# A change to a kernel

A Trainium2 kernel in raw Bass. Each change is traced through the code before it is run; then its result is given, and at the end why.

## The inputs

From the reference program:

~~~python
D_MODEL = 2048
BATCH = 1
SEQ = 256
DEPTH = 1
DEC_BATCH = 8
DEC_SEQ = 8
PAST_LEN = 256
PAGE_SIZE = 128
HEAD_DIM = 128
NSA_HEADS = 8
NSA_KV_HEADS = 2
NSA_GROUP = NSA_HEADS // NSA_KV_HEADS
CMP_LEN = 32
CMP_STRIDE = 16
SEL_BLOCK = 64
SEL_TOP_N = 16
WINDOW = 512
FORCE_BONUS = 1.0e4
MOBA_HEADS = 4
MOBA_BLOCK = 256
MOBA_TOP_K = 3
MEM_HEADS = 4
N_MEM = 256
NSA_Q_BLOCK = 64
MOBA_Q_BLOCK = 32
NSA_WIDTH = NSA_HEADS * HEAD_DIM
NSA_KV_WIDTH = NSA_KV_HEADS * HEAD_DIM
MOBA_WIDTH = MOBA_HEADS * HEAD_DIM
MEM_WIDTH = MEM_HEADS * HEAD_DIM
N_BRANCH = 3
IN_SPLITS = (NSA_WIDTH, 2 * NSA_KV_WIDTH, 2 * NSA_KV_WIDTH, 2 * NSA_KV_WIDTH, 3 * NSA_HEADS, NSA_WIDTH,
             MOBA_WIDTH, 2 * MOBA_WIDTH, MOBA_WIDTH, MEM_WIDTH, MEM_WIDTH, N_BRANCH * D_MODEL)
IN_WIDTH = sum(IN_SPLITS)
RMS_EPS = 1e-6
NEG_INF = -1e30
kernel_name = 'hybrid_nsa_moba_memory_step'
_drawn_inputs = setup_inputs
def setup_inputs(seed: int = 0) -> dict:
    key = jax.random.key(seed)
    ks = jax.random.split(key, 24)
    f32 = jnp.float32
    n_pages = PAST_LEN // PAGE_SIZE
    n_pool = (5 * DEC_BATCH * n_pages + 3) // 4
    win_rows = min(WINDOW, PAST_LEN)
    def nrm(k, shape, scale):
        return jax.random.normal(k, shape, f32) * scale
    page_table = jax.random.permutation(ks[0], n_pool)[:DEC_BATCH * n_pages].reshape(DEC_BATCH, n_pages).astype(jnp.int32)
    return {
        'x_prompt': nrm(ks[1], (BATCH, SEQ, D_MODEL), 1.0),
        'x_sample': nrm(ks[2], (DEC_BATCH, DEC_SEQ, D_MODEL), 1.0),
        'cache_cmp_kv': nrm(ks[3], (DEPTH, n_pool, PAGE_SIZE, 2, NSA_KV_HEADS, HEAD_DIM), 1.0),
        'cache_sel_kv': nrm(ks[4], (DEPTH, n_pool, PAGE_SIZE, 2, NSA_KV_HEADS, HEAD_DIM), 1.0),
        'cache_moba_kv': nrm(ks[5], (DEPTH, n_pool, PAGE_SIZE, 2, MOBA_HEADS, HEAD_DIM), 1.0),
        'cache_win_kv': nrm(ks[6], (DEPTH, DEC_BATCH, win_rows, 2, NSA_KV_HEADS, HEAD_DIM), 1.0),
        'cache_mem_kv': nrm(ks[7], (DEPTH, DEC_BATCH, N_MEM, 2, MEM_HEADS, HEAD_DIM), 1.0),
        'page_table': page_table,
        'mem_prompt': nrm(ks[8], (BATCH, N_MEM, D_MODEL), 1.0),
        'norm_g': 1.0 + nrm(ks[9], (DEPTH, D_MODEL), 0.1),
        'w_in': nrm(ks[10], (DEPTH, D_MODEL, IN_WIDTH), D_MODEL ** -0.5),
        'phi_pos': nrm(ks[11], (DEPTH, 2, CMP_LEN, HEAD_DIM), 0.1),
        'phi_w1': nrm(ks[12], (DEPTH, 2, CMP_LEN, HEAD_DIM, HEAD_DIM), (CMP_LEN * HEAD_DIM) ** -0.5),
        'phi_w2': nrm(ks[13], (DEPTH, 2, HEAD_DIM, HEAD_DIM), HEAD_DIM ** -0.5),
        'mem_norm_g': 1.0 + nrm(ks[14], (DEPTH, D_MODEL), 0.1),
        'w_mem_kv': nrm(ks[15], (DEPTH, D_MODEL, 2 * MEM_WIDTH), D_MODEL ** -0.5),
        'w_br_nsa': nrm(ks[16], (DEPTH, NSA_WIDTH, D_MODEL), NSA_WIDTH ** -0.5),
        'w_br_moba': nrm(ks[17], (DEPTH, MOBA_WIDTH, D_MODEL), MOBA_WIDTH ** -0.5),
        'w_br_mem': nrm(ks[18], (DEPTH, MEM_WIDTH, D_MODEL), MEM_WIDTH ** -0.5),
        'w_out': nrm(ks[19], (DEPTH, D_MODEL, D_MODEL), D_MODEL ** -0.5),
        'final_norm_g': 1.0 + nrm(ks[20], (D_MODEL,), 0.1),
    }
def setup_inputs(seed=0):
    import zlib
    import numpy as np
    out = dict(_drawn_inputs(seed))
    spreads = {}
    factors = {'phi_pos': 5.805}
    for name, (base, spread) in spreads.items():
        noise = np.random.default_rng([zlib.crc32(name.encode()), seed]).standard_normal(out[name].shape)
        drawn = base * np.exp(spread * noise) if base else spread * noise
        out[name] = jnp.asarray(drawn.astype(out[name].dtype))
    for name, factor in factors.items():
        out[name] = (out[name] * factor).astype(out[name].dtype)
    return out
~~~

## The kernel

This version passes the check below. Parts that the changes do not touch are left out, as marked.

~~~python
import numpy as np
import concourse.bass as bass
from concourse import mybir
from contextlib import ExitStack
P = 128
D_MODEL, SEQ, DEC_BATCH, DEC_SEQ, PAST, PAGE = 2048, 256, 8, 8, 256, 128
HD, NSA_H, GROUPS, MOBA_H, MEM_H, N_MEM = 128, 8, 2, 4, 4, 256
REP = NSA_H // GROUPS
CMP_LEN, CMP_STRIDE = 32, 16
N_CMP = SEQ // CMP_STRIDE - 1
EPS = 1e-6
NEG = -1e30
KB = D_MODEL // P
N_SMP = DEC_BATCH * DEC_SEQ
TOK = SEQ + N_SMP
HEADS = NSA_H + MOBA_H + MEM_H
PAGES = PAST // PAGE
KEYS_S = PAST + DEC_SEQ
SEQS = DEC_BATCH + 1
# ... lines 20 to 23 left out
J_K, J_MEM, J_CMP, J_Q, J_PHI, J_V, J_Z, J_G0, J_MRG, J_OUT, J_END = 0, 4, 8, 10, 16, 20, 24, 32, 40, 64, 72
NGP = 32
# ... lines 26 to 32 left out
class Chain:
# ... lines 34 to 41 left out
    def add(self, ins):
# ... lines 43 to 47 left out
    def link(self, ins):
        self.wait(self.add(ins))
    def settle(self):
        self.n, self.at = self.n + self.at, 0
def build(nc, A):
    ctx = ExitStack()
    with ctx:
# ... lines 55 to 64 left out
        def fixed(name, shape, dt=f32):
            t = at(name, shape, dt, top[0])
            top[0] += -(-4 * int(np.prod(shape[1:])) // 32) * 32
            return t
        raw = fixed("raw", [P, 2, KB, P])
        w_hi = fixed("w_hi", [P, 2, KB, P], f32r)
        w_lo = fixed("w_lo", [P, 2, KB, P], f32r)
        h_hi = fixed("h_hi", [P, KB, TOK], f32r)
        h_lo = fixed("h_lo", [P, KB, TOK], f32r)
        ident = fixed("ident", [P, P])
# ... lines 75 to 77 left out
        dist = fixed("dist", [P, 2 * SEQ])
        mask_cmp = fixed("mask_cmp", [P, 2, CMP_STRIDE])
# ... lines 80 to 92 left out
        kc = fixed("kc", [P, SEQS * GROUPS, N_CMP])
# ... lines 94 to 96 left out
        Z_, O_, Q_, K_, V_, G_ = F, F + 20480, F + 40960, F + 61440, F + 81920, F + 94208
# ... lines 98 to 106 left out
        q_t = at("q_t", [P, HEADS, TOK], f32, Q_)
        kv_t = at("kv_t", [P, 16, TOK], f32, K_)
# ... lines 109 to 118 left out
        o_t = at("o_t", [P, HEADS, TOK], f32, O_)
# ... lines 120 to 125 left out
        p_sel = fixed("p_sel", [P, 384])
# ... lines 127 to 131 left out
        pt_x = fixed("pt_x", [P, 2, SEQ])
        vc_g = fixed("vc_g", [P, P])
        z_tmp = fixed("z_tmp", [P, TOK])
        p_c = at("p_c", [P, 2, P], f32, Z_ + 15 * 4 * TOK)
# ... lines 136 to 139 left out
        o_rows = fixed("o_rows", [P, 3, P])
# ... lines 141 to 145 left out
        vs_sel = fixed("vs_sel", [P, 2, 2 * P])
        vs_win = fixed("vs_win", [P, 2, 2 * P])
        vs_moba = fixed("vs_moba", [P, 2, 4 * P])
        vs_mem = fixed("vs_mem", [P, 2, 4 * P])
        assert top[0] <= G_
        top[0] = G_
# ... lines 152 to 159 stand in the diff
        vs_new = fixed("vs_new", [P, 8 * P])
        ptb = [fixed(f"ptb{n}", [P, 3, P]) for n in range(2)]
        top[0] = used_up
        oz = fixed("oz", [P, 2, TOK])
        g12 = fixed("g12", [P, 2, 2, TOK])
# ... lines 165 to 174 left out
        bank = [ctx.enter_context(nc.psum_tensor(f"bank{n}", [P, 512], f32)) for n in range(8)]
        W, (S0, S1, S2, P0, P1, OB) = bank[:2], bank[2:]
# ... lines 177 to 180 left out
        raw_ready, hi_ready, lo_ready, mm_done, w_free = [two(n) for n in ("raw_ready", "hi_ready", "lo_ready", "mm_done", "w_free")]
# ... lines 182 to 184 left out
        v_hi_rdy, v_lo_rdy = sem("v_hi_rdy"), sem("v_lo_rdy")
        (gains_in, ones_rdy, wg0_rdy, hi1_rdy, lo1_rdy, x_squared, m_squared, x_summed, m_summed, ss_done, rms_v, rms_r, hi_x, lo_x, hi_m, lo_m, gn_in, gn_rdy, gn_done, gn_copied,
         consts_in, g_turned, g_tanh, g_rows, pages_in, cmp_in, pos_in, own_cmp, hid_x, hid_e, hid_rdy, kc_done,
         kc_rdy, v_turned, v_rows_rdy, kv_out, gate_wr, gate_rd, vnew_wr, win_wr) = [sem(n) for n in (
# ... lines 189 to 191 left out
        (s_ready, vc_rdy, max_rdy, exp_done, p_ready, pt_ready, pt_copied, o_ready, o_copied, z_rdy, z_tanh, z_done, g0_rdy,
         smp_saved, pt_win_copied) = [sem(n) for n in ("s_ready vc_rdy max_rdy exp_done p_ready pt_ready pt_copied o_ready "
# ... lines 194 to 206 left out
        def cross_rows(i, q):
            flat = p_x[:].rearrange("p q n -> p (q n)")
# ... lines 209 to 212 left out
        def _(sp):
# ... lines 214 to 240 left out
            sp.wait_ge(mm_done[0], 2)
# ... lines 242 to 247 left out
            for u in range(2):
                sp.wait_ge(mm_done[u], J_MEM + 5)
# ... lines 250 to 256 left out
            sp.wait_ge(lo_ready[1], J_V + 1)
            for n in range(4):
                sp.dma_start(raw[:, 1, 4 * n:4 * n + 4, :].rearrange("p k c -> p (k c)"),
                             A["stream"][2 * J_V + 1, :, 4 * n * P:(4 * n + 4) * P]).then_inc(v_raw_in[n], 16)
# ... lines 261 to 272 left out
            def load_values(b):
# ... lines 274 to 279 left out
                sp.dma_start(vs_new[0:DEC_SEQ, :], vnew_dram[b * DEC_SEQ:(b + 1) * DEC_SEQ, :]).then_inc(vs_in, 16)
            for i in range(NSA_H):
                weight_tile(1, J_Z + i + 1)
                if i == NSA_H - 1:
                    sp.wait_ge(o_ready, NSA_H)
# ... lines 285 to 288 left out
                if i == NSA_H - 2:
                    sp.wait_ge(s_ready, 3 * NSA_H)
                    sp.wait_ge(kv_out, 32)
                    sp.wait_ge(smp_saved, 2)
# ... lines 293 to 307 left out
            for n, (k0, k1) in enumerate(OUT_PARTS):
                sp.wait_ge(y_rdy, n + 1)
                sp.dma_start(A["y_out"][k0:k1].rearrange("t p c -> p t c"), y_out[:, k0:k1, :]).then_inc(y_wr, 16)
            sp.wait_ge(y_wr, 16 * len(OUT_PARTS))
        @block.gpsimd
        def _(pool):
# ... lines 314 to 319 left out
            pool.wait_ge(mm_done[1], 4)
            pool.dma_start(pages[:], A["page_table"]).then_inc(pages_in, 16)
            for dst, name in ((w_phi2, "phi_w2"), (dist, "dist"), (mask_cmp, "mask_cmp"),
                              (vis_cmp, "vis_cmp"), (slopes, "slopes"), (ident, "ident")):
                pool.dma_start(dst[:], A[name]).then_inc(consts_in, 16)
# ... lines 325 to 328 left out
            for k in range(3):
                for h in range(NSA_H):
                    if k == 0:
                        dst = gate_smpc[h * DEC_SEQ:(h + 1) * DEC_SEQ, :]
                    else:
                        r0 = (k - 1) * 64 + h * DEC_SEQ
                        dst = gate_smp[r0:r0 + DEC_SEQ, :]
                    with nc.allow_non_contiguous_dma(reason="few gates"):
                        pool.dma_start(dst, src[k, h]).then_inc(gate_rd, 16)
            for u in range(2):
                pool.wait_ge(mm_done[u], J_MEM + 5)
            pool.dma_start(cmp_t[:, :, 2 * SEQS, :], A["phi_pos"]).then_inc(pos_in, 16)
            for u in range(2):
                pool.wait_ge(w_free[u], J_CMP + 2 + 1)
            pool.dma_start(A["mem_out"][0:4].rearrange("t p c -> p t c"), kv_t[:, 12:16, 0:N_MEM]).then_inc(kv_out, 16)
            pool.dma_start(A["kv_out"][0:12].rearrange("t p c -> p t c"), kv_t[:, 0:12, :]).then_inc(kv_out, 16)
            for u in range(2):
                pool.wait_ge(w_free[u], J_V + 1)
            nc.gpsimd.tensor_copy(q_smp[:].rearrange("p b h t -> p h b t"), q_t[:, :, SEQ:TOK].rearrange("p h (b t) -> p h b t", t=DEC_SEQ)).then_inc(smp_saved, 1)
            nc.gpsimd.tensor_copy(k_smp[:], kv_t[:, 4:12, SEQ:TOK]).then_inc(smp_saved, 1)
# ... lines 349 to 355 stand in the diff
            pool.wait_ge(s_ready, 3 * NSA_H)
            for b in range(DEC_BATCH):
                if b:
                    pool.wait_ge(bs_ready, 3 * b)
                cols = slice(b * DEC_SEQ, (b + 1) * DEC_SEQ)
                nc.gpsimd.tensor_copy(kt_nsa[:, :, PAST:KEYS_S], k_smp[:, 0:4, cols]).then_inc(b_staged, 1)
                nc.gpsimd.tensor_copy(kt_moba[:, :, PAST:KEYS_S], k_smp[:, 4:8, cols]).then_inc(b_staged, 1)
                nc.gpsimd.tensor_copy(qb_pad[:, :, 0:DEC_SEQ], q_smp[:, b, NSA_H:HEADS, :]).then_inc(b_staged, 1)
                if b == 0:
                    pool.wait_ge(o_ready, NSA_H)
                    nc.gpsimd.memset(vs_new[:], 0.0).then_inc(new_zero, 1)
            for n in range(DEC_BATCH):
                pool.wait_ge(mm_done[1], J_MRG + 2 * n + 2)
                pool.dma_start(A["win_old"][n], A["cache_win"][n]).then_inc(win_wr, 16)
            for u in range(2):
                pool.wait_ge(mm_done[u], J_OUT + 1)
# ... lines 372 to 374 left out
            with pool.Fori(0, KB // 2 - 1) as k:
                for u in range(2):
                    pool.wait_ge(w_free[u], k + (J_OUT + 2))
                    nc.gpsimd.tensor_tensor(y_sq[:, u, :], one(y_t, k * 2 + u), one(y_t, k * 2 + u), ALU.mult).then_inc(y_sums, 1)
                    pool.wait_ge(y_sums, k * 4 + (2 * u + 2))
                    nc.gpsimd.tensor_tensor(y_ss[:], y_ss[:], y_sq[:, u, :], ALU.add).then_inc(y_sums, 1)
            pool.wait_ge(w_free[0], J_END + 1)
            nc.gpsimd.tensor_tensor(y_sq[:, 0, :], y_t[:, KB - 2, :], y_t[:, KB - 2, :], ALU.mult).then_inc(y_sums, 1)
            pool.wait_ge(y_sums, 2 * KB - 2)
            nc.gpsimd.tensor_tensor(y_ss[:], y_ss[:], y_sq[:, 0, :], ALU.add).then_inc(y_sums, 1)
            pool.wait_ge(win_wr, 16 * DEC_BATCH)
            pool.wait_ge(kv_out, 32)
# ... lines 387 to 389 left out
        def _(act):
            def split_hi(u, j):
                act.wait_ge(raw_ready[u], j * 16 + 16)
                act.wait_ge(mm_done[u], j + 1)
                nc.scalar.activation(w_hi[:, u], raw[:, u], ACT.Copy).then_inc(hi_ready[u], 1)
# ... lines 395 to 397 left out
            def high_part(hi, x, gain, n, done):
                for kb in range(4 * n, 4 * n + 4):
                    nc.scalar.activation(hi[:, kb, :], x[:, kb, :], ACT.Identity, scale=gains[:, gain, kb:kb + 1]).then_inc(done, 1)
# ... lines 401 to 408 left out
            for n in range(4):
                act.wait_ge(raw1_in[n], 16)
                nc.scalar.activation(w_hi[:, 1, 4 * n:4 * n + 4], raw[:, 1, 4 * n:4 * n + 4], ACT.Copy).then_inc(hi1_rdy, 1)
# ... lines 412 to 439 left out
            def turned_v(u, n, idx, m, new):
# ... lines 441 to 445 left out
                nc.scalar.activation(v_rows[:, :, bass.ds(idx * P, P)],
                                     tb[:, 0:256].rearrange("p (n d) -> p n d", n=2), ACT.Copy).then_inc(v_rows_rdy, 1)
                if new is None:
                    act.dma_start(A["mem_out"][bass.ds(m + 4, 1)].rearrange("a p c -> p (a c)"), v_tmp[:, u, 0:N_MEM]).then_inc(v_out[u], 16)
                else:
                    act.dma_start(A["kv_out"][bass.ds(m + 12, 1)].rearrange("a p c -> p (a c)"), v_tmp[:, u, :]).then_inc(v_out[u], 16)
# ... lines 452 to 471 left out
            act.wait_ge(mm_done[1], J_V + 1)
            for n in range(4):
                act.wait_ge(v_raw_in[n], 16)
                nc.scalar.activation(w_hi[:, 1, 4 * n:4 * n + 4], raw[:, 1, 4 * n:4 * n + 4], ACT.Copy).then_inc(v_hi_rdy, 1)
            act.sem_inc(hi_ready[1], 1)
            def value_pair(k):
                for u in range(2):
                    split_hi(u, k + (J_V + 1))
                for u in range(2):
                    turned_v(u, k * 2 + (4 + u), k * 2 + u, k * 2 + u, k * 2 + u)
# ... lines 482 to 498 left out
            def sample_exps(b):
# ... lines 500 to 506 left out
                nc.scalar.activation(pb_mem[:], S2[:, 0:N_MEM], ACT.Exp, bias=nmx[:, 3:4], accum_out=sums[:, 3:4]).then_inc(bexp_done, 1)
# ... lines 508 to 517 left out
            for i in range(NSA_H):
                act.wait_ge(pt_ready, i * 3 + 2)
                nc.scalar.activation(pt_ab[:, 1, :], P1[:], ACT.Copy).then_inc(pt_win_copied, 1)
                z_tanh_tile(0, i)
                act.wait_ge(o_ready, i + 1)
                nc.scalar.activation(o_t[:, i, 0:SEQ], OB[:, 0:SEQ], ACT.Copy)
                nc.scalar.activation(o_t[:, i + NSA_H, 0:SEQ], OB[:, SEQ:2 * SEQ], ACT.Copy).then_inc(o_copied, 1)
                if i + 1 < NSA_H:
# ... lines 526 to 529 left out
            def gate0_tile(u, b):
                split_hi(u, b + (J_G0 + 1))
                act.wait_ge(w_free[u], b + (J_G0 + 2))
                nc.scalar.activation(g0_t[:, b * 2 + u, :], g0_t[:, b * 2 + u, :], ACT.Tanh, scale=0.5).then_inc(g0_rdy, 1)
            for b in range(DEC_BATCH):
                gate0_tile(0, b)
# ... lines 536 to 543 stand in the diff
                    act.wait_ge(oz_rdy, h + 1)
                    nc.scalar.activation(oz_hi[:, h, :], oz[:, h % 2, :], ACT.Copy).then_inc(oz_hi_rdy, 1)
            oz_high(0, 4)
            for k in range(KB // 2):
                for br in range(2):
                    for u in range(2):
                        split_hi(u, k * 3 + (J_MRG + br + 1))
                        act.wait_ge(w_free[u], k * 3 + (J_MRG + br + 2))
# ... lines 552 to 554 left out
                for u in range(2):
                    split_hi(u, k * 3 + (J_MRG + 3))
                    act.wait_ge(mrg_rdy, k * 2 + u + 1)
                    nc.scalar.activation(mrg_hi[:, k * 2 + u, :], bt[:, 0, :], ACT.Copy).then_inc(mrg_hi_rdy, 1)
            def gained_block(kb):
                act.wait_ge(w_free[kb % 2], kb // 2 + (J_OUT + 2))
                nc.scalar.activation(y_out[:, kb, :], y_t[:, kb, :], ACT.Identity, scale=gains[:, 2, kb:kb + 1]).then_inc(y_gained, 1)
# ... lines 562 to 571 left out
        def _(dve):
            ch = Chain(dve, dve_chain)
            def split_lo(u, j):
                dve.wait_ge(hi_ready[u], j + 1)
                nc.vector.tensor_tensor(w_lo[:, u], raw[:, u], w_hi[:, u].bitcast(f32), ALU.subtract).then_inc(lo_ready[u], 1)
            for u in range(2):
                dve.sem_inc(lo_ready[u], 1)
                dve.sem_inc(w_free[u], 1)
# ... lines 580 to 583 left out
            def root_input(n, total, v_sem):
                nc.vector.tensor_scalar(rt[:, 0, 0:n], total, 1.0 / D_MODEL, EPS, ALU.mult, ALU.add).then_inc(v_sem, 1)
# ... lines 586 to 593 left out
            def low_part(lo, x, hi, gain, n, ready, done):
                for kb in range(4 * n, 4 * n + 4):
                    dve.wait_ge(ready, kb + 1)
                    nc.vector.scalar_tensor_tensor(lo[:, kb, :], x[:, kb, :], gains[:, gain, kb:kb + 1], hi[:, kb, :].bitcast(f32),
                                                   ALU.mult, ALU.subtract).then_inc(done, 1)
            def key_tile(n, bk, j):
                dve.wait_ge(mm_done[n % 2], j + 2)
                nc.vector.tensor_tensor(kv_t[:, 4 + n, :], bk[:, 0:TOK], inv[:], ALU.mult).then_inc(w_free[n % 2], 1)
# ... lines 602 to 608 left out
            def add_quarter(sq, n, squared, summed):
                dve.wait_ge(squared, n + 1)
                nc.vector.tensor_tensor(sq[:, 0:4], sq[:, 0:4], sq[:, 4 * n:4 * n + 4], ALU.add).then_inc(summed, 1)
                dve.wait_ge(summed, n)
            def add_last(sq, total, summed):
                nc.vector.tensor_tensor(sq[:, 0:2], sq[:, 0:2], sq[:, 2:4], ALU.add).then_inc(summed, 1)
                dve.wait_ge(summed, 4)
                nc.vector.tensor_tensor(total, sq[:, 0, :], sq[:, 1, :], ALU.add).then_inc(summed, 1)
# ... lines 617 to 666 left out
            nc.vector.tensor_scalar(gate_rows[:], gate_rows[:], 0.5, 0.5, ALU.mult, ALU.add).then_inc(g_rows, 1)
# ... lines 668 to 671 left out
            for k in range(2):
                for u in range(2):
                    dve.wait_ge(mm_done[u], J_MEM + 2 + k)
                    nc.vector.tensor_tensor(kv_t[:, 12 + 2 * k + u, 0:N_MEM], ((S0, S1), W)[k][u][:, 0:N_MEM], inv_m[:], ALU.mult).then_inc(w_free[u], 1)
                    split_lo(u, J_MEM + 1 + k)
            def value_tile(u, j, m, n, scale):
                dve.wait_ge(mm_done[u], j + 2)
                dve.wait_ge(v_out[u], m * 16 + 16)
                nc.vector.tensor_tensor(v_tmp[:, u, 0:n], W[u][:, 0:n], scale[:, 0:n], ALU.mult).then_inc(w_free[u], 1)
# ... lines 681 to 684 left out
            for k in range(2):
                for u in range(2):
                    dve.wait_ge(mm_done[u], J_CMP + k + 2)
                    ch.link(nc.vector.tensor_tensor(kv_t[:, 2 * k + u, :], W[u][:, 0:TOK], inv[:], ALU.mult))
                    dve.sem_inc(w_free[u], 1)
# ... lines 690 to 694 left out
            def query_tile(u, j, slot):
                dve.wait_ge(mm_done[u], j + 2)
                nc.vector.scalar_tensor_tensor(slot, W[u][:, 0:TOK], SCALE, inv[:], ALU.mult, ALU.mult).then_inc(w_free[u], 1)
# ... lines 698 to 702 left out
            dve.wait_ge(mm_done[1], J_PHI + 1)
            nc.vector.scalar_tensor_tensor(q_t[:, 11, :], W[1][:, 0:TOK], SCALE, inv[:], ALU.mult, ALU.mult).then_inc(w_free[1], 1)
            def hidden_in(c):
                bk = (S0, S1)[c]
                ch.link(nc.vector.tensor_copy(st[:, c:c + 1], bk[:, 289:290]))
                nc.vector.tensor_scalar_add(hx[:, c, 0:270].rearrange("p (q n) -> p q n", n=N_CMP),
                                            bk[:, 1:289].rearrange("p (q n) -> p q n", n=CMP_STRIDE)[:, :, 0:N_CMP],
                                            st[:, c:c + 1]).then_inc(hid_x, 1)
            def hidden_out(c):
                dve.wait_ge(hid_e, c + 1)
                ch.link(nc.vector.tensor_scalar(he[:, c, 0:270], he[:, c, 0:270], 0.5, 0.5, ALU.mult, ALU.add))
                nc.vector.tensor_tensor(hid[:, c, :], hx[:, c, 0:270], he[:, c, 0:270], ALU.mult).then_inc(hid_rdy, 1)
            for k in range(4):
                query_tile(0, J_PHI + k, q_t[:, 12 + k, :])
                dve.wait_ge(mm_done[1], J_PHI + k + 2)
                dve.sem_inc(hi_ready[1], 1)
                dve.sem_inc(lo_ready[1], 1)
                dve.sem_inc(w_free[1], 1)
# ... lines 721 to 723 left out
            for n in range(4):
                dve.wait_ge(v_hi_rdy, n + 1)
                nc.vector.tensor_tensor(w_lo[:, 1, 4 * n:4 * n + 4], raw[:, 1, 4 * n:4 * n + 4], w_hi[:, 1, 4 * n:4 * n + 4].bitcast(f32),
                                        ALU.subtract).then_inc(v_lo_rdy, 1)
            dve.wait_ge(v_lo_rdy, 4)
# ... lines 729 to 743 stand in the diff
                ch.link(nc.vector.scalar_tensor_tensor(p_win[:], dist[:, 128:512], slope, S1[:, 0:384], ALU.mult, ALU.add))
                nc.vector.reduce_max(nmx[:, 4:5], p_win[:, 0:128], AX, negate=True)
                nc.vector.reduce_max(nmx[:, 5:6], p_win[:, 128:384], AX, negate=True).then_inc(max_rdy, 1)
                if i % REP == 0:
                    nc.vector.tensor_copy(vc_g[0:N_CMP, :], S1[0:N_CMP, 384:512]).then_inc(vc_rdy, 1)
                dve.wait_ge(s_ready, i * 3 + 3)
                if i < MOBA_H:
                    ch.link(nc.vector.scalar_tensor_tensor(p_x[:].rearrange("p q n -> p (q n)")[:, 0:384],
                                                           dist[:, 128:512], slope_x, S2[:, 0:384], ALU.mult, ALU.add))
                    nc.vector.reduce_max(nmx[:, 6:7], cross_rows(i, 0), AX, negate=True)
                    nc.vector.reduce_max(nmx[:, 7:8], cross_rows(i, 1), AX, negate=True).then_inc(max_rdy, 1)
                else:
                    ch.link(nc.vector.scalar_tensor_tensor(p_x[:].rearrange("p q n -> p (q n)"),
                                                           dist[:], slope_x, S2[:],
                                                           ALU.mult, ALU.add))
                    nc.vector.reduce_max(nmx[:, 6:8], p_x[:], AX, negate=True).then_inc(max_rdy, 1)
                dve.wait_ge(exp_done, i * 8 + 6)
                ch.link(nc.vector.reciprocal(rsc[:, 0:6], sums[:, 0:6]))
# ... lines 762 to 767 left out
                scale_p(p_sel[:, 128:384], 3, 1, 1).then_inc(p_ready, 1)
# ... lines 769 to 774 left out
            def sample_softmax(b):
# ... lines 776 to 787 left out
                nc.vector.tensor_copy(vs_new[32:32 + N_CMP, 0:2 * P], S2[32:32 + N_CMP, 256:512]).then_inc(bvc_rdy, 1)
                nc.vector.reduce_max(nmx[:, 3:4], S2[:, 0:N_MEM], AX, negate=True).then_inc(bmax_rdy, 1)
# ... lines 790 to 803 left out
            dve.wait_ge(kv_out, 32)
            dve.wait_ge(hid_rdy, 2)
            nc.vector.memset(vc_g[:], 0.0).then_inc(pc_zero, 1)
            nc.vector.memset(p_c[:], 0.0).then_inc(pc_zero, 1)
# ... lines 808 to 813 left out
            def z_scaled(u, i):
                dve.wait_ge(mm_done[u], i + (J_Z + 2))
                ch.link(nc.vector.tensor_tensor(z_t[:, i * 2 + u, :], W[u][:, 0:TOK], inv[:], ALU.mult))
                dve.sem_inc(w_free[u], 1)
                dve.sem_inc(z_rdy, 1)
                split_lo(u, i + (J_Z + 1))
            def z_gated(u, i):
                slot = z_t[:, i * 2 + u, :]
                dve.wait_ge(z_tanh, i * 2 + (u + 1))
                nc.vector.scalar_tensor_tensor(slot, z_tmp[:], 1.0, slot, ALU.add, ALU.mult).then_inc(z_done, 1)
            for i in range(NSA_H):
                dve.wait_ge(pt_ready, i * 3 + 1)
                nc.vector.tensor_copy(pt_ab[:, 0, :], P0[:]).then_inc(pt_copied, 1)
                dve.wait_ge(pt_ready, i * 3 + 3)
                cols = 384 if i < MOBA_H else 512
                nc.vector.tensor_copy(pt_x[:].rearrange("p n q -> p (n q)")[:, 0:cols], S2[:, 0:cols]).then_inc(pt_copied, 1)
                z_scaled(0, i)
# ... lines 831 to 837 stand in the diff
                    dve.wait_ge(pb_zero, 2)
                    sample_softmax(0)
                z_gated(0, i)
                z_scaled(1, i)
                z_gated(1, i)
            def gate0_scaled(u, b):
                dve.wait_ge(mm_done[u], b + (J_G0 + 2))
                nc.vector.tensor_tensor(g0_t[:, b * 2 + u, :], W[u][:, 0:TOK], inv[:], ALU.mult).then_inc(w_free[u], 1)
            dve.wait_ge(z_done, HEADS)
            for b in range(DEC_BATCH):
# ... lines 848 to 851 left out
                dve.wait_ge(bpt_ready, b * 3 + 3)
                nc.vector.tensor_copy(ptb_mem[:].rearrange("p n c -> p (n c)"), S2[:, 0:256]).then_inc(bpt_copied, 1)
                gate0_scaled(0, b)
                dve.wait_ge(brow_ready, b + 1)
                nc.vector.tensor_copy(o_rows[:].rearrange("p n c -> p (n c)"), OB[:, 0:384]).then_inc(brow_copied, 1)
# ... lines 857 to 862 stand in the diff
                for h in range(h0, h1, 2):
                    for u in range(2):
                        if h:
                            dve.wait_ge(oz_lo_rdy, h + u - 1)
                        nc.vector.scalar_tensor_tensor(oz[:, u, :], o_t[:, h + u, :], 0.5, z_t[:, h + u, :], ALU.mult,
                                                       ALU.mult).then_inc(oz_rdy, 1)
                    for u in range(2):
                        dve.wait_ge(oz_hi_rdy, h + u + 1)
# ... lines 871 to 877 stand in the diff
                    for u in range(2):
                        dve.wait_ge(mm_done[u], k * 3 + (J_MRG + br + 2))
                        nc.vector.tensor_tensor(g12[:, u, br, :], W[u][:, 0:TOK], inv[:], ALU.mult).then_inc(w_free[u], 1)
                        split_lo(u, k * 3 + (J_MRG + br + 1))
                        if k == 0 and br * 2 + u < 3:
                            oz_split(4 + 4 * (br * 2 + u), 8 + 4 * (br * 2 + u))
                for u in range(2):
                    banks = ((S0, S1, S2), (P0, P1, OB))[u]
                    dve.wait_ge(mm_done[u], k * 3 + (J_MRG + 4))
# ... lines 887 to 889 left out
                    nc.vector.scalar_tensor_tensor(bt[:, 0, :], g0_t[:, k * 2 + u, :], 1.0, banks[0][:, 0:TOK], ALU.add, ALU.mult)
                    ch.link(nc.vector.scalar_tensor_tensor(bt[:, 1, :], g12[:, u, 0, :], 1.0, banks[1][:, 0:TOK], ALU.add, ALU.mult))
                    nc.vector.scalar_tensor_tensor(bt[:, 2, :], g12[:, u, 1, :], 1.0, banks[2][:, 0:TOK], ALU.add,
                                                   ALU.mult).then_inc(w_free[u], 1)
                    ch.link(nc.vector.tensor_tensor(bt[:, 0, :], bt[:, 0, :], bt[:, 1, :], ALU.add))
                    dve.wait_ge(w_free[u], k * 3 + (J_MRG + 4))
                    nc.vector.tensor_tensor(bt[:, 0, :], bt[:, 0, :], bt[:, 2, :], ALU.add).then_inc(mrg_rdy, 1)
# ... lines 897 to 900 left out
            def out_block(u, k):
                dve.wait_ge(mm_done[u], k + (J_OUT + 2))
                nc.vector.scalar_tensor_tensor(one(y_t, k * 2 + u), W[u][:, 0:TOK], 0.5, one(y_t, k * 2 + u), ALU.mult,
                                               ALU.add).then_inc(w_free[u], 1)
# ... lines 905 to 913 left out
            for u in range(2):
                dve.wait_ge(mm_done[u], J_END + 1)
                nc.vector.scalar_tensor_tensor(y_t[:, KB - 2 + u, :], W[u][:, 0:TOK], 0.5, y_t[:, KB - 2 + u, :], ALU.mult,
                                               ALU.add).then_inc(w_free[u], 1)
            dve.wait_ge(w_free[1], J_END + 1)
# ... lines 919 to 921 left out
            nc.vector.tensor_scalar(v, S0[:, 0:3], 1.0 / D_MODEL, EPS, ALU.mult, ALU.add).then_inc(y_v, 1)
# ... lines 923 to 927 left out
            for n in range(3):
                nc.vector.tensor_scalar_mul(y_diag[:, n, :], ident[:], st[:, 3 + n:4 + n]).then_inc(y_turned, 1)
# ... lines 930 to 935 left out
        def _(pe):
            for u in range(2):
                pe.sem_inc(mm_done[u], 1)
            def part(u, j, hi, lo, n, kbs, out=None, first=0, last=KB - 1, spare=False):
                if kbs[0] == 0:
                    pe.wait_ge(lo_ready[u], j + 2)
                    if not spare:
                        pe.wait_ge(w_free[u], j + 1)
                out = W[u] if out is None else out
                for kb in kbs:
                    nc.tensor.matmul(out[:, 0:n], w_hi[:, u, kb, :], hi[:, kb, :], start=(kb == first), stop=False)
                    nc.tensor.matmul(out[:, 0:n], w_hi[:, u, kb, :], lo[:, kb, :], start=False, stop=False)
                    mm = nc.tensor.matmul(out[:, 0:n], w_lo[:, u, kb, :], hi[:, kb, :], start=False, stop=(kb == last))
                if kbs[-1] == KB - 1:
                    mm.then_inc(mm_done[u], 1)
            ALL, PART_A, PART_B, PART_C = range(KB), range(0, 5), range(5, 10), range(10, KB)
# ... lines 952 to 959 left out
            for kb in range(KB):
                if kb % 4 == 0:
                    pe.wait_ge(x_in[kb // 4], 32)
                    pe.wait_ge(wg0_rdy, kb // 4 + 1)
                mm = nc.tensor.matmul(W[0][:, 0:TOK], raw[:, 0, kb, :], x_t[:, kb, :], start=(kb == 0), stop=(kb == KB - 1))
            mm.then_inc(mm_done[0], 1)
# ... lines 966 to 971 left out
            for kb in range(KB):
                if kb % 4 == 0:
                    pe.wait_ge(lo1_rdy, kb // 4 + 1)
                pe.wait_ge(lo_x, kb + 1)
# ... lines 976 to 978 left out
            mm.then_inc(mm_done[1], 1)
# ... lines 980 to 985 left out
            for u in range(2):
                pe.wait_ge(w_free[u], 2)
# ... lines 988 to 996 left out
            for u in range(2):
                pe.wait_ge(w_free[u], 3)
                part(u, J_MEM, m_hi, m_lo, N_MEM, ALL, (S0, S1)[u], spare=True)
            for u in range(2):
                pe.wait_ge(w_free[u], 5)
# ... lines 1002 to 1004 left out
            with pe.Fori(0, 2) as k:
                for u in range(2):
                    part(u, k + (J_MEM + 2), m_hi, m_lo, N_MEM, ALL)
                for u in range(2):
                    pe.wait_ge(w_free[u], k + (J_MEM + 4))
                    turn_value(u, k * 2 + u, 2)
            for j in range(J_CMP, J_CMP + 2):
                for u in range(2):
                    part(u, j, h_hi, h_lo, TOK, ALL)
            with pe.Fori(0, J_PHI - J_Q) as k:
                for u in range(2):
                    part(u, k + J_Q, h_hi, h_lo, TOK, ALL)
            pe.wait_ge(cmp_in, 16 * PAGES * 2 * DEC_BATCH)
# ... lines 1018 to 1021 left out
            for k in range(4):
                part(0, J_PHI + k, h_hi, h_lo, TOK, ALL)
                c, m = k // 2, k % 2
                out = (S0, S1)[c][:, 1 - m:1 - m + width].rearrange("p (q g n) -> p q g n", g=PAGES, n=PAGE // CMP_STRIDE)
                pe.wait_ge(raw_ready[1], (J_PHI + k) * 16 + 16)
                for s in range(CMP_STRIDE):
                    mm = nc.tensor.matmul(out, raw[:, 1, s, :], blocks[:, c, s], start=(m + s == 0),
                                          stop=(m == 1 and s == CMP_STRIDE - 1), skip_group_check=True)
# ... lines 1030 to 1061 stand in the diff
                mm.then_inc(s_ready, 1)
                c1 = P if i < MOBA_H else SEQ
                if i >= MOBA_H:
                    nc.tensor.matmul(S2[:, 0:P], q_t[:, i + NSA_H, 0:P], kv_t[:, i + 8, P:SEQ], start=True, stop=True)
                nc.tensor.matmul(S2[:, c1 - P:c1], q_t[:, i + NSA_H, 0:P], kv_t[:, i + 8, 0:P], start=True, stop=True)
                nc.tensor.matmul(S2[:, c1:c1 + SEQ], q_t[:, i + NSA_H, P:SEQ], kv_t[:, i + 8, 0:SEQ],
                                 start=True, stop=True).then_inc(s_ready, 1)
            def prompt_turn(i):
                if i == 0:
                    pe.wait_ge(v_rows_rdy, 12 + 2)
                for n, (bk, p) in enumerate(((P0, p_sel), (P1, p_win))):
                    pe.wait_ge(p_ready, i * 3 + (n + 1))
                    nc.tensor.transpose(bk[:, 384:512], p_c[:, n, :], ident[:])
                    for m in range(3):
                        mm = nc.tensor.transpose(bk[:, m * P:(m + 1) * P], p[:, m * P:(m + 1) * P], ident[:])
                    mm.then_inc(pt_ready, 1)
                pe.wait_ge(p_ready, i * 3 + 3)
                if i < MOBA_H:
                    flat = p_x[:].rearrange("p q n -> p (q n)")
                    for m in range(3):
                        mm = nc.tensor.transpose(S2[:, m * P:(m + 1) * P], flat[:, m * P:(m + 1) * P], ident[:])
                else:
                    for kb in range(2):
                        for q in range(2):
                            c0 = P * (kb ^ (1 - q))
                            mm = nc.tensor.transpose(S2[:, kb * SEQ + q * P:kb * SEQ + (q + 1) * P], p_x[:, q, c0:c0 + P], ident[:])
                mm.then_inc(pt_ready, 1)
            def prompt_values(i):
# ... lines 1090 to 1100 left out
                if i < MOBA_H:
                    flat = pt_x[:].rearrange("p n q -> p (n q)")
# ... lines 1103 to 1110 left out
            def sample_scores(b):
# ... lines 1112 to 1121 left out
                for h in range(MOBA_H):
                    mm = nc.tensor.matmul(S1[32 * h:32 * h + 32, 0:KEYS_S], qb_pad[:, h, :], kt_moba[:, h, :], start=True, stop=True)
                mm.then_inc(bs_ready, 1)
                for g in range(GROUPS):
                    h0 = (b * 2 + g) * N_CMP
                    nc.tensor.matmul(S2[32:32 + N_CMP, 256 + g * P:256 + (g + 1) * P], hid[:, 1, h0:h0 + N_CMP], w_phi2[:, 1, :],
                                     start=True, stop=True)
                for h in range(MEM_H):
                    mm = nc.tensor.matmul(S2[32 * h:32 * h + 32, 0:N_MEM], qb_pad[:, MOBA_H + h, :], kt_mem[:, h, :], start=True, stop=True)
                mm.then_inc(bs_ready, 1)
            def sample_turn(b):
                for n, (bk, p) in enumerate(((P0, pb_nsa), (P1, pb_moba), (S2, pb_mem))):
                    pe.wait_ge(bp_ready, b * 3 + (n + 1))
                    for m in range(3 if n < 2 else 2):
                        mm = nc.tensor.transpose(bk[:, m * P:(m + 1) * P], p[:, m * P:(m + 1) * P], ident[:])
                    mm.then_inc(bpt_ready, 1)
            def sample_values(b):
                pe.wait_ge(bpt_copied, b * 3 + 3)
                pe.wait_ge(vs_in, b * 112 + 112)
# ... lines 1141 to 1147 stand in the diff
                        r = slice(32 * n, 32 * n + 32)
                        if m < 2:
                            nc.tensor.matmul(OB[r, 0:P], ptb[0][:, m, r], vs[:, m, n % 2 * P:n % 2 * P + P], start=(m == 0), stop=False)
                        else:
                            nc.tensor.matmul(OB[r, 0:P], ptb[0][:, 2, r], vs_new[:, n * P:(n + 1) * P], start=False, stop=True)
                for m in range(3):
                    for n in range(4):
                        r = slice(32 * n, 32 * n + 32)
                        if m < 2:
                            nc.tensor.matmul(OB[r, P:2 * P], ptb[1][:, m, r], vs_moba[:, m, n * P:(n + 1) * P], start=(m == 0), stop=False)
                        else:
                            nc.tensor.matmul(OB[r, P:2 * P], ptb[1][:, 2, r], vs_new[:, (4 + n) * P:(5 + n) * P], start=False, stop=True)
                for m in range(2):
                    for n in range(4):
                        r = slice(32 * n, 32 * n + 32)
                        mm = nc.tensor.matmul(OB[r, 2 * P:3 * P], ptb_mem[:, m, r], vs_mem[:, m, n * P:(n + 1) * P],
                                              start=(m == 0), stop=(m == 1))
# ... lines 1165 to 1180 stand in the diff
                part(0, i + J_Z, h_hi, h_lo, TOK, PART_B)
                part(0, i + J_Z, h_hi, h_lo, TOK, PART_C)
                prompt_values(i)
# ... lines 1184 to 1190 stand in the diff
                part(0, b + J_G0, h_hi, h_lo, TOK, PART_A)
                sample_turn(b)
                part(0, b + J_G0, h_hi, h_lo, TOK, PART_B)
                part(0, b + J_G0, h_hi, h_lo, TOK, PART_C)
                sample_values(b)
                if b + 1 < DEC_BATCH:
                    sample_scores(b + 1)
                part(1, b + J_G0, h_hi, h_lo, TOK, PART_A)
                sample_columns(b)
                part(1, b + J_G0, h_hi, h_lo, TOK, PART_B)
                part(1, b + J_G0, h_hi, h_lo, TOK, PART_C)
            for k in range(KB // 2):
                for br in range(2):
                    for u in range(2):
                        part(u, k * 3 + (J_MRG + br), h_hi, h_lo, TOK, ALL)
                for u in range(2):
                    banks = ((S0, S1, S2), (P0, P1, OB))[u]
                    j = k * 3 + (J_MRG + 2)
                    for bk, h0, h1 in ((banks[0], 0, 8), (banks[1], 8, 12), (banks[2], 12, 16)):
# ... lines 1210 to 1235 left out
def kernel(**inputs):
# ... lines 1237 to 1260 left out
    dist = np.where(s <= q, s - q, NEG).astype(np.float32)
    dist = np.concatenate([dist[:P, P:], dist[:P, :P], dist[P:]], 1)
    ends = np.arange(N_CMP) * CMP_STRIDE + CMP_LEN - 1
    seen = ends[None, :] <= np.arange(SEQ)[:, None]
    mask_cmp = np.zeros((P, 2, CMP_STRIDE), np.float32)
# ... lines 1266 to 1272 left out
    bias_nsa = np.tile((s_nsa[:, None, None] * d_smp).reshape(64, KEYS_S), (2, 1)).astype(np.float32)
    bias_moba = np.zeros((MOBA_H, 32, KEYS_S), np.float32)
# ... lines 1275 to 1277 left out
    x = np.concatenate([a["x_prompt"].reshape(SEQ, D_MODEL), a["x_sample"].reshape(N_SMP, D_MODEL)], 0)
    w_gn = np.zeros((P, KB, NGP), np.float32)
    w_gn[:, :, :NG] = w_in[:, W_GN:W_GN + NG].reshape(KB, P, NG).transpose(1, 0, 2)
    pos = np.zeros((P, 2, PAST), np.float32)
    pos[:, :, :CMP_LEN] = a["phi_pos"][0].transpose(2, 0, 1)
    host = {
        "w_gn": w_gn, "fold": np.tile(np.eye(NGP, dtype=np.float32), (P // NGP, 1)),
# ... lines 1285 to 1287 left out
        "gains": np.stack([a["norm_g"][0], a["mem_norm_g"][0], a["final_norm_g"]]).reshape(3, KB, P).transpose(2, 0, 1),
# ... lines 1289 to 1291 left out
        "cmp_pages": cmp_c.transpose(0, 2, 4, 3, 1).reshape(n_pool, 2, HD, GROUPS, PAGE // CMP_STRIDE, CMP_STRIDE
                                                            ).swapaxes(4, 5).reshape(n_pool, 2, HD, GROUPS, PAGE),
        "sel_k": keys_t(sel_c[:, :, 0]), "sel_v": sel_c[:, :, 1].reshape(n_pool, PAGE, -1),
        "moba_k": keys_t(moba_c[:, :, 0]), "moba_v": moba_c[:, :, 1].reshape(n_pool, PAGE, -1),
        "win_k": keys_t(win_c[:, :, 0]), "win_v": win_c[:, :, 1].reshape(DEC_BATCH, 2, P, -1),
# ... lines 1297 to 1304 stand in the diff
    nc = bacc.Bacc("TRN2", target_bir_lowering=False, num_devices=1)
    A, arrays = {"n_pool": n_pool}, {}
    for name, v in host.items():
        arrays["in_" + name] = np.ascontiguousarray(v)
        A[name] = nc.dram_tensor("in_" + name, v.shape, mybir.dt.from_np(v.dtype), kind="ExternalInput").ap()
# ... lines 1310 to 1316 left out
    def pick(ks, vs):
        both = np.stack([kv[:, ks], kv[:, vs]], 1)
        return both[:SEQ][None, None], both[SEQ:].reshape(1, DEC_BATCH, DEC_SEQ, 2, -1, HD)
# ... lines 1320 to 1327 left out
    return tuple(np.ascontiguousarray(v) for v in out)
~~~

## The check

Each version is built for the chip and then run in the instruction-level simulator with its race detector on. The run must end, and the outputs must be finite and agree with the reference within bounds. A version can fail by a data race, a semaphore race, a deadlock, NaN or inf, wrong values, a read of memory that it has not written, or a refusal by the build. The simulator fills memory that was never written with NaN and refuses most reads of bytes that still belong to an earlier tile.

## Change 1, to the kernel above

~~~diff
--- before.py
+++ after.py
@@ -152,8 +152,7 @@
         bias_nsa = fixed("bias_nsa", [P, KEYS_S])
         bias_moba = fixed("bias_moba", [P, KEYS_S])
         qb_pad = fixed("qb_pad", [P, 8, 32])
-        pick_nsa = fixed("pick_nsa", [P, 64])
-        pick_x = fixed("pick_x", [P, 32])
+        o_win = fixed("o_win", [P, 64])
         ptb_mem = fixed("ptb_mem", [P, 2, P])
         assert top[0] <= G_ + 4608
         top[0] = G_ + 4608
@@ -349,7 +348,7 @@
             pool.wait_ge(v_rows_rdy, 12 + 2)
             pool.dma_start(vnew_dram, v_new[64:P].rearrange("p t d -> p (t d)")).then_inc(vnew_wr, 16)
             pool.wait_ge(vnew_wr, 16)
-            for dst, name in ((bias_nsa, "bias_nsa"), (bias_moba, "bias_moba"), (pick_nsa, "pick_nsa"), (pick_x, "pick_x")):
+            for dst, name in ((bias_nsa, "bias_nsa"), (bias_moba, "bias_moba")):
                 pool.dma_start(dst[:], A[name]).then_inc(bias_in, 16)
             nc.gpsimd.memset(qb_pad[:], 0.0).then_inc(pad_zero, 1)
             pool.wait_ge(pad_zero, 1)
@@ -536,8 +535,9 @@
                 if b + 1 < DEC_BATCH:
                     sample_exps(b + 1)
                 act.wait_ge(bo_ready, b + 1)
-                nc.scalar.activation(o_t[:, :, SEQ + b * DEC_SEQ:SEQ + (b + 1) * DEC_SEQ],
-                                     OB[:, 384:512].rearrange("p (h t) -> p h t", t=DEC_SEQ), ACT.Copy).then_inc(bo_copied, 1)
+                nc.scalar.activation(o_win[:], OB[:, 64:P], ACT.Copy).then_inc(bo_copied, 1)
+                nc.scalar.activation(o_t[:, NSA_H:HEADS, SEQ + b * DEC_SEQ:SEQ + (b + 1) * DEC_SEQ],
+                                     OB[:, P:3 * P].rearrange("p (h t) -> p h t", t=32)[:, :, 0:DEC_SEQ], ACT.Copy).then_inc(bo_copied, 1)
                 gate0_tile(1, b)
             def oz_high(h0, h1):
                 for h in range(h0, h1):
@@ -729,15 +729,20 @@
             dve.sem_inc(lo_ready[1], 1)
             dve.wait_ge(kc_done, 1)
             nc.vector.tensor_copy(kc[:].rearrange("p s n -> p (s n)"), S2[:, 0:270]).then_inc(kc_rdy, 1)
+            dve.wait_ge(kv_out, 32)
+            dve.wait_ge(smp_saved, 2)
+            for g in range(GROUPS):
+                own = S2[:, (2 * DEC_BATCH + g) * N_CMP:(2 * DEC_BATCH + g + 1) * N_CMP]
+                nc.vector.tensor_copy(kv_t[:, 3 + g, TOK - N_CMP:TOK], own)
+                nc.vector.tensor_copy(kv_t[:, 4 + g, SEQ:SEQ + N_CMP], own).then_inc(kc_rdy, 1)
             def prompt_softmax(i):
                 slope = slopes[:, i:i + 1]
                 slope_x = slopes[:, i + NSA_H:i + NSA_H + 1]
                 dve.wait_ge(s_ready, i * 3 + 1)
-                ch.link(nc.vector.tensor_tensor(p_c[:, :, 0:N_CMP],
-                                                S0[:, 384:416].rearrange("p (q n) -> p q n", q=2)[:, :, 0:N_CMP],
-                                                mask_cmp[:, :, 0:N_CMP], ALU.add))
+                nc.vector.tensor_tensor(p_c[:, 0, 0:N_CMP], S0[:, 0:N_CMP], mask_cmp[:, 0, 0:N_CMP], ALU.add)
+                ch.link(nc.vector.tensor_tensor(p_c[:, 1, 0:N_CMP], S0[:, 384 + N_CMP:384 + 2 * N_CMP], mask_cmp[:, 1, 0:N_CMP], ALU.add))
                 nc.vector.reduce_max(nmx[:, 0:2], p_c[:, :, 0:N_CMP], AX, negate=True).then_inc(max_rdy, 1)
-                ch.link(nc.vector.scalar_tensor_tensor(p_sel[:], dist[:, 128:512], slope, S0[:, 0:384], ALU.mult, ALU.add))
+                ch.link(nc.vector.scalar_tensor_tensor(p_sel[:], dist[:, 128:512], slope, S0[:, N_CMP:384 + N_CMP], ALU.mult, ALU.add))
                 nc.vector.reduce_max(nmx[:, 2:3], p_sel[:, 0:128], AX, negate=True)
                 nc.vector.reduce_max(nmx[:, 3:4], p_sel[:, 128:384], AX, negate=True).then_inc(max_rdy, 1)
                 dve.wait_ge(s_ready, i * 3 + 2)
@@ -831,7 +836,7 @@
                 if i + 1 < NSA_H:
                     prompt_softmax(i + 1)
                 else:
-                    dve.wait_ge(bias_in, 64)
+                    dve.wait_ge(bias_in, 32)
                     dve.wait_ge(gate_rd, 24 * 16)
                     nc.vector.memset(pb_nsa[:, KEYS_S:3 * P], 0.0).then_inc(pb_zero, 1)
                     nc.vector.memset(pb_moba[:, KEYS_S:3 * P], 0.0).then_inc(pb_zero, 1)
@@ -857,6 +862,11 @@
                 split_lo(0, b + (J_G0 + 1))
                 if b + 1 < DEC_BATCH:
                     sample_softmax(b + 1)
+                dve.wait_ge(bo_ready, b + 1)
+                dve.wait_ge(bo_copied, 3 * b + 1)
+                nc.vector.tensor_tensor(o_t[:, 0:NSA_H, SEQ + b * DEC_SEQ:SEQ + (b + 1) * DEC_SEQ],
+                                        OB[:, 0:64].rearrange("p (h t) -> p h t", t=DEC_SEQ),
+                                        o_win[:].rearrange("p (h t) -> p h t", t=DEC_SEQ), ALU.add).then_inc(bo_copied, 1)
                 gate0_scaled(1, b)
                 split_lo(1, b + (J_G0 + 1))
             def oz_split(h0, h1):
@@ -871,7 +881,7 @@
                         nc.vector.tensor_tensor(oz_lo[:, h + u, :], oz[:, u, :], oz_hi[:, h + u, :].bitcast(f32),
                                                 ALU.subtract).then_inc(oz_lo_rdy, 1)
             dve.wait_ge(o_copied, NSA_H)
-            dve.wait_ge(bo_copied, DEC_BATCH)
+            dve.wait_ge(bo_copied, 3 * DEC_BATCH)
             oz_split(0, 4)
             for k in range(KB // 2):
                 for br in range(2):
@@ -1030,32 +1040,35 @@
                 mm.then_inc(mm_done[1], 1)
             pe.wait_ge(hid_rdy, 1)
             nc.tensor.matmul(S2[:, 0:270], w_phi2[:, 0, :], hid[:, 0, :], start=True, stop=True).then_inc(kc_done, 1)
-            def value_pair(k):
-                for u in range(2):
-                    if u and isinstance(k, int) and k == 0:
-                        pe.wait_ge(w_free[1], J_V + 1)
-                        for kb in ALL:
-                            if kb % 4 == 0:
-                                pe.wait_ge(v_lo_rdy, kb // 4 + 1)
-                            nc.tensor.matmul(W[1][:, 0:TOK], w_hi[:, 1, kb, :], h_hi[:, kb, :], start=(kb == 0), stop=False)
-                            nc.tensor.matmul(W[1][:, 0:TOK], w_hi[:, 1, kb, :], h_lo[:, kb, :], start=False, stop=False)
-                            mm = nc.tensor.matmul(W[1][:, 0:TOK], w_lo[:, 1, kb, :], h_hi[:, kb, :], start=False, stop=(kb == KB - 1))
-                        mm.then_inc(mm_done[1], 1)
-                    else:
-                        part(u, k + J_V, h_hi, h_lo, TOK, ALL)
+            def turn_pair(k):
                 for u in range(2):
                     pe.wait_ge(w_free[u], k + (J_V + 2))
                     turn_value(u, k * 2 + (u + 4), 3)
+            def first_value_pair():
+                part(0, J_V, h_hi, h_lo, TOK, ALL)
+                pe.wait_ge(w_free[1], J_V + 1)
+                for kb in ALL:
+                    if kb % 4 == 0:
+                        pe.wait_ge(v_lo_rdy, kb // 4 + 1)
+                    nc.tensor.matmul(W[1][:, 0:TOK], w_hi[:, 1, kb, :], h_hi[:, kb, :], start=(kb == 0), stop=False)
+                    nc.tensor.matmul(W[1][:, 0:TOK], w_hi[:, 1, kb, :], h_lo[:, kb, :], start=False, stop=False)
+                    mm = nc.tensor.matmul(W[1][:, 0:TOK], w_lo[:, 1, kb, :], h_hi[:, kb, :], start=False, stop=(kb == KB - 1))
+                mm.then_inc(mm_done[1], 1)
+            def value_pair(k):
+                part(0, k + J_V, h_hi, h_lo, TOK, range(0, 3))
+                turn_pair(k - 1)
+                part(0, k + J_V, h_hi, h_lo, TOK, range(3, KB))
+                part(1, k + J_V, h_hi, h_lo, TOK, ALL)
             def prompt_scores(i):
                 g = i // REP
-                for q in range(2):
-                    nc.tensor.matmul(S0[:, 384 + 16 * q:384 + 16 * q + N_CMP], q_t[:, i, q * P:(q + 1) * P],
-                                     kc[:, 2 * DEC_BATCH + g, :], start=True, stop=True)
-                for bk, tile_k in ((S0, g + 4), (S1, g + 6)):
-                    nc.tensor.matmul(bk[:, 0:128], q_t[:, i, 0:P], kv_t[:, tile_k, 0:P], start=True, stop=True)
-                    mm = nc.tensor.matmul(bk[:, 128:384], q_t[:, i, P:SEQ], kv_t[:, tile_k, 0:SEQ], start=True, stop=True)
-                    if bk is S0:
-                        mm.then_inc(s_ready, 1)
+                flat = kv_t[:].rearrange("p a c -> p (a c)")
+                k0 = (g + 4) * TOK
+                c0 = N_CMP + P
+                nc.tensor.matmul(S0[:, 0:c0], q_t[:, i, 0:P], flat[:, k0 - N_CMP:k0 + P], start=True, stop=True)
+                nc.tensor.matmul(S0[:, c0:c0 + SEQ + N_CMP], q_t[:, i, P:SEQ], flat[:, k0:k0 + SEQ + N_CMP],
+                                 start=True, stop=True).then_inc(s_ready, 1)
+                nc.tensor.matmul(S1[:, 0:128], q_t[:, i, 0:P], kv_t[:, g + 6, 0:P], start=True, stop=True)
+                mm = nc.tensor.matmul(S1[:, 128:384], q_t[:, i, P:SEQ], kv_t[:, g + 6, 0:SEQ], start=True, stop=True)
                 if i % REP == 0:
                     mm = nc.tensor.matmul(S1[0:N_CMP, 384:512], hid[:, 1, (2 * DEC_BATCH + g) * N_CMP:(2 * DEC_BATCH + g + 1) * N_CMP],
                                           w_phi2[:, 1, :], start=True, stop=True)
@@ -1141,7 +1154,7 @@
                 pe.wait_ge(bvc_rdy, b + 1)
                 if b == 0:
                     pe.wait_ge(o_copied, NSA_H)
-                pe.wait_ge(bo_copied, b)
+                pe.wait_ge(bo_copied, 3 * b)
                 for m in range(3):
                     for n in range(4):
                         vs = (vs_sel, vs_win)[n // 2]
@@ -1165,16 +1178,16 @@
                 mm.then_inc(brow_ready, 1)
             def sample_columns(b):
                 pe.wait_ge(brow_copied, b + 1)
-                pe.wait_ge(bo_copied, b)
-                nc.tensor.matmul(OB[:, 384:448], o_rows[:, 0, :], pick_nsa[:], start=True, stop=True)
-                nc.tensor.matmul(OB[:, 448:480], o_rows[:, 1, :], pick_x[:], start=True, stop=True)
-                nc.tensor.matmul(OB[:, 480:512], o_rows[:, 2, :], pick_x[:], start=True, stop=True).then_inc(bo_ready, 1)
-            value_pair(0)
+                for m in range(3):
+                    mm = nc.tensor.transpose(OB[:, m * P:(m + 1) * P], o_rows[:, m, :], ident[:])
+                mm.then_inc(bo_ready, 1)
+            first_value_pair()
             with pe.Fori(1, 3) as k:
                 value_pair(k)
-            pe.wait_ge(kc_rdy, 1)
+            pe.wait_ge(kc_rdy, 3)
             prompt_scores(0)
             value_pair(3)
+            turn_pair(3)
             for i in range(NSA_H):
                 part(0, i + J_Z, h_hi, h_lo, TOK, PART_A)
                 prompt_turn(i)
@@ -1184,7 +1197,7 @@
                 if i + 1 < NSA_H:
                     prompt_scores(i + 1)
                 else:
-                    pe.wait_ge(bias_in, 64)
+                    pe.wait_ge(bias_in, 32)
                     sample_scores(0)
                 part(1, i + J_Z, h_hi, h_lo, TOK, ALL)
             for b in range(DEC_BATCH):
@@ -1297,8 +1310,6 @@
         "mem_k": keys_t(mem_c[:, :, 0]), "mem_v": mem_c[:, :, 1].reshape(DEC_BATCH, 2, P, -1),
         "cache_win": win_c.reshape(DEC_BATCH, PAST, -1),
         "dist": dist, "mask_cmp": mask_cmp, "vis_cmp": vis, "slopes": slopes,
-        "pick_nsa": np.tile(np.eye(64, dtype=np.float32), (2, 1)),
-        "pick_x": np.kron(np.eye(4), np.eye(32, DEC_SEQ)).astype(np.float32),
         "bias_nsa": bias_nsa, "bias_moba": bias_moba.reshape(P, KEYS_S), "ident": np.eye(P, dtype=np.float32),
     }
     out_shapes = {"y_out": (KB, P, TOK), "kv_out": (20, P, TOK), "mem_out": (8, P, N_MEM), "win_old": (DEC_BATCH, PAST, 4 * HD)}
~~~

### Trace

1. The hunks in order.
- Allocation: `pick_nsa` and `pick_x` go, `o_win` [P, 64] comes; the region shrinks.
- Pool: two DMAs on `bias_in` instead of four.
- ACT: two copies out of `OB`, each `bo_copied` +1.
- DVE: four copies from `S2` into `kv_t` tiles 3, 4, 5 behind `kv_out` and `smp_saved`; `kc_rdy` gains 2; `prompt_softmax` reads new `S0` columns.
- DVE: `bias_in` 64 becomes 32.
- DVE: a new add of `OB[:, 0:64]` and `o_win` into `o_t`, `bo_copied` +1.
- DVE: the last `bo_copied` wait becomes 24.
- PE: `value_pair` is split, the turn lags one pair; `prompt_scores` reads a flat `kv_t`.
- PE: `sample_values` waits `bo_copied` at `3 * b`.
- PE: `sample_columns` transposes into `OB[:, 0:384]`; `kc_rdy` wait is 3; `turn_pair(3)` is added.
- PE: `bias_in` 32.
- Host: two inputs go.

2. `bias_in`: two DMAs at 16 give 32, the full count, and both waits read 32.

3. Do the `kv_t` writes wait for the earlier readers? Written: g=0, tile 3 columns 305:320 and tile 4 columns 256:271; g=1, tile 4 columns 305:320 and tile 5 columns 256:271. Pool's `kv_out` DMA reads `kv_t[:, 0:12, :]`; `dve.wait_ge(kv_out, 32)` is the total of both printed DMAs. Pool's `k_smp` copy reads `kv_t[:, 4:12, SEQ:TOK]`; `smp_saved` at 2 covers it. Pool reaches the two `smp_saved` copies after `w_free[u]` at `J_V + 1` = 21, which DVE raises in the `J_PHI` loop (trip k=3 brings it from 20 to 21), ahead of the new waits. No cycle forms. Readers in the omitted lines cannot be traced.

4. `kc_rdy`: the `kc` copy gives 1, the second copy of each g one more, total 3, PE's constant. The first copy of each g carries no increment; the Trainium skill, page "PSUM — Partial Sum Buffer", states that the VectorE queue is strict FIFO, and the later copy carries the count. The source `S2[:, 240:255]` and `S2[:, 255:270]` lies inside the 270 columns behind `kc_done`. `prompt_scores(0)` rewrites `S2` only after `kc_rdy` at 3.

5. Indices in `prompt_scores`. For g=0, `k0` = 1280; `flat[:, 1265:1408]` is tile 3 columns 305:320 and then tile 4 columns 0:128, 143 wide, into `S0[:, 0:143]`. The second read `flat[:, 1280:1551]` is 256 keys and then the 15 copied columns, into `S0[:, 143:414]`. For g=1, `k0` = 1600 starts at 1585, tile 4 column 305, and ends at tile 5 column 271. So `S0` holds cmp q0 at 0:15, sel at 15:143 and 143:399, cmp q1 at 399:414. DVE reads `0:N_CMP`, `384 + N_CMP:384 + 2 * N_CMP` = 399:414, and 15:399. All three match, 414 fits one bank, and both matmuls are single groups.

6. The lagged turn: does PE stall or overwrite `W`? `value_pair(1)` enters `part(0, 21, ...)`, which waits `lo_ready[0]` at 23 and `w_free[0]` at 22; 22 is raised by `value_tile` once it has read `W[0]` of j=20. ACT's `value_pair(0)` runs `split_hi(u, 21)` before `turned_v`, needing `mm_done[u]` at 22, which j=20 gives. `turn_pair(0)` waits `w_free[u]` at 22. `part(0, 21, ..., range(3, KB))` has no waits and ends the group, raising `mm_done[0]` to 23 after both turns are issued. `value_tile` for j=21 overwrites `v_tmp` only after that count, and the last matmul of the queue carries it. ACT's `turned_v` follows the turns, and its `v_out` count feeds `value_tile` for j=21; PE issued the turns without needing that. For k=3, `turn_pair(2)` waits 24 and the added `turn_pair(3)` waits 25. The bodies of `turn_value`, of `turned_v`'s head, the bank behind `tb` and the DVE value loop are left out, so their overlap with `prompt_scores(0)` and the open `W[0]` group cannot be traced.

7. `OB` on the PE side. `sample_columns(b)` lost `pe.wait_ge(bo_copied, b)`. It overwrites `OB[:, 0:384]` after `brow_copied` at b+1, which DVE's copy into `o_rows` raises. The readers of batch b-1 are covered earlier on PE by `pe.wait_ge(bo_copied, 3 * b)` in `sample_values(b)`. Can 3b be met early? No increment of batch b exists before `bo_ready` reaches b+1, which PE raises later, so 3b is the full count. Operands are fp32 [128, 128] with `ident`, output in PSUM.

8. `bo_copied` on the DVE side, trip by trip. At b=0 the semaphore is 0. ACT copies `o_win` (1), then copies into `o_t` (2). DVE waits `bo_ready` at 1 and `bo_copied` at 1, then adds and increments. Value 1 can only come from the `o_win` copy, since DVE's own increment lies behind the wait. At b=3 the start is 9 and the wait is 10; at b=7 the start is 21, the wait 22, the end 24 = `3 * DEC_BATCH`. The waits 3b+1, 3b and 24 each have one meaning. 3b+2 could come from either engine, and nothing waits on it. `o_win` is written before its read, and its next write at b+1 follows `bo_ready` at b+2, behind PE's wait at 3(b+1).

9. What does ACT do while DVE runs the add? At `bo_copied` = 3b+1 ACT's next instruction is the copy from `OB[:, P:3 * P]`, with no wait before it. DVE is released by the same increment and reads `OB[:, 0:64]`. Nothing orders the two: DVE waits for 3b+1, not 3b+2, and ACT never waits for DVE here. Both read the one bank `OB` on all 128 partitions, so on all four quadrants. The page "PSUM — Partial Sum Buffer" states that any two engines on one bank and quadrant collide, a ScalarE read with a VectorE read included, and disjoint columns included. Before the change only ACT read `OB` in this phase, with DVE's `o_rows` copy ordered ahead through `brow_copied` and `bo_ready`. The pair is new and unordered on each of the eight trips. That is a PSUM bank conflict.

10. Remaining operands and values. The add has one PSUM input and one SBUF input from partition 0. Old `pick_nsa` summed rows r and r+64; the transpose puts those at columns 0:64 and 64:128, summed through `o_win`. Old `pick_x` took rows 32h+t for t below 8; the view `(h t)` with t=32 over 256 columns takes the same, heads 8 to 15. The two writes into `o_t` hit heads 0:8 and 8:16, disjoint. ACT now reads transposed pad rows in no column it selects.

11. Weighing. Steps 2 to 8 and 10 close on printed lines; steps 3 and 6 leave omitted lines untraced. The fault in step 9 has no ordering line on any schedule and first arises at b=0 of the sample loop. The shared `bo_copied` has an ambiguous value but no wait on it, so a semaphore race ranks lower. The pair is two reads of disjoint bytes, and the Trainium skill does not say whether the simulator's detector reports that. The forecast is a data race in the form of a bank conflict on `OB`.

Verdict before the run: it fails with a data race (chance of passing: 38 in 100).

### Result

The version failed with a data race.

~~~text
PsumBankConflict: PSUM bank conflict (core 0): DVE READ(bank7) and the earlier Activation READ(bank7) both use PSUM bank 7, partitions 0-31, and nothing orders them: the earlier instruction is Activation instruction #265 and engine DVE is only synchronized with Activation instructions through #264.
Prior Instruction I-2106 : ACT Activation out=[dt.float32@o_t_96_set+2816:[[5120, 128], [320, 8], [1, 8]]] in=[dt.float32@bank7_set+128:[[512, 128], [32, 8], [1, 8]], 0, 1, 0] func=ActivationFunctionType.Copy  update:S[bo_copied]++1
Current Instruction I-3497 : DVE TensorTensor wait:S[bo_copied]>=1 out=[dt.float32@o_t_96_set+256:[[5120, 128], [320, 8], [1, 8]]] in=[dt.float32@bank7_set:[[512, 128], [1, 64]], dt.float32@o_win_124_set:[[64, 128], [1, 64]]] op=AluOpType.add  update:S[bo_copied]++1
~~~

## Trying a fix

Step 9 of the trace found this: ACT #265, I-2106, is the second copy, reading `bank7` from column 128; DVE's I-3497 reads columns 0:64 after `bo_copied` at 1, which reaches only #264. A repair can put the add behind both ACT copies: `3 * b + 2`.

~~~diff
--- before.py
+++ after.py
@@ -864,5 +864,5 @@
                     sample_softmax(b + 1)
                 dve.wait_ge(bo_ready, b + 1)
-                dve.wait_ge(bo_copied, 3 * b + 1)
+                dve.wait_ge(bo_copied, 3 * b + 2)
                 nc.vector.tensor_tensor(o_t[:, 0:NSA_H, SEQ + b * DEC_SEQ:SEQ + (b + 1) * DEC_SEQ],
                                         OB[:, 0:64].rearrange("p (h t) -> p h t", t=DEC_SEQ),
~~~

At 3b+2 both ACT copies of the batch have finished, since the third increment lies behind DVE's own wait. ACT reads `OB` again only after PE has passed `3 * (b + 1)`, so the pair is ordered on all eight trips. The totals 3b and 24 stay. ACT never waits for the add before its second copy, so no new cycle forms. The remaining risk is a fault in values or in a later phase that the first stop hid. Chance of passing: 90 in 100.

The patched version passed the check.

The run confirms that waiting for `3 * b + 2` orders the add behind both ACT copies, and that no later fault shows in this check; the patched version was not run on a chip. The patch cures the fault. It gives up the overlap of the add with ACT's second copy, which shared the bank. The split turns, the flat `kv_t` reads and the transposes stay.

## Why change 1 failed

The rule that decides the case is that two engines may not access one PSUM bank and quadrant unordered, even as two reads of disjoint columns. It comes from the PSUM page named in step 9, and the message agrees. Before the change these lines were protected because ACT alone read what `sample_columns` wrote to `OB`, with DVE's `o_rows` copy ordered ahead of it.

A chip could be harmed too, where the two reads overlap in time: that page reports `PSUM_COLLISION` with status 1004 and mostly wrong data for colliding readers (not run for this kernel).

The trace in hindsight. Step 9 decided it, with the right pair, bank and wait. The result settles the doubt in step 11: the detector does report two reads of disjoint columns in one bank. Step 6 left `turn_value`, the head of `turned_v`, the bank behind `tb` and the DVE value loop untraced, and step 3 left omitted readers of `kv_t` untraced; the patched version keeps that code, so neither fails this check. The trace named no second fault. The value 3b+2, which step 8 calls ambiguous, is the one that the patched version waits on, and that wait leaves ACT as its only source.

To carry over. When a change splits the evacuation of one PSUM bank between ScalarE and VectorE, check that each access of one engine is ordered, in either direction, against every access of the other to the same bank and quadrant, not just against the copy whose data it needs. Disjoint columns and read-only access do not make the overlap safe; different quadrants or different banks do.
